# A change to a kernel

A Trainium2 kernel in Tile. Each change is traced through the code before it is run; then its result is given, and at the end why.

## The inputs

From the reference program:

~~~python
D_MODEL = 2048
BATCH = 1
SEQ = 256
DEPTH = 2
GRID_W = 64
N_BRANCH = 4
BRANCH_W = D_MODEL // N_BRANCH
SHORT_CONV = 3
HEAD_DIM = 64
N_Q_HEADS = BRANCH_W // HEAD_DIM
N_KV_HEADS = 2
KV_W = N_KV_HEADS * HEAD_DIM
Q_BLOCK = 128
ROPE_THETA = 10000.0
RWKV_N = 64
RWKV_H = BRANCH_W // RWKV_N
DECAY_LORA = 96
ICLR_LORA = 96
LONG_CONV = 31
RMS_EPS = 1e-6
GN_EPS = 64e-5
LN_EPS = 1e-5
SPLIT_SIZES = (
    BRANCH_W, BRANCH_W, BRANCH_W, BRANCH_W,
    BRANCH_W, KV_W, KV_W, BRANCH_W,
    BRANCH_W, BRANCH_W, BRANCH_W, BRANCH_W,
    BRANCH_W, BRANCH_W, BRANCH_W,
    N_BRANCH * D_MODEL,
)
P_IN = 13 * BRANCH_W + 2 * KV_W + N_BRANCH * D_MODEL
kernel_name = "bidir_parallel_hybrid_conv_gqa_rwkv7_conformer"
_first_inputs = setup_inputs
_narrow_inputs = setup_inputs
~~~

The reference program's inputs, by name, type and shape:

~~~text
x: float32 [1, 256, 2048]
norm_g: float32 [2, 2048]
w_in: float32 [2, 2048, 15104]
b_gate: float32 [2, 4, 2048]
conv_a_w: float32 [2, 3, 512]
q_norm_g: float32 [2, 64]
k_norm_g: float32 [2, 64]
w0: float32 [2, 2, 512]
w_lora_a: float32 [2, 2, 2048, 96]
w_lora_b: float32 [2, 2, 96, 512]
a0: float32 [2, 2, 512]
a_lora_a: float32 [2, 2, 2048, 96]
a_lora_b: float32 [2, 2, 96, 512]
mu_rkv: float32 [2, 2, 3, 512]
k_k: float32 [2, 512]
k_a: float32 [2, 512]
r_k: float32 [2, 8, 64]
gn_g: float32 [2, 512]
gn_b: float32 [2, 512]
dw_w: float32 [2, 31, 512]
dw_b: float32 [2, 512]
ln_g: float32 [2, 512]
ln_b: float32 [2, 512]
w_branch: float32 [2, 4, 512, 2048]
w_out: float32 [2, 2048, 2048]
final_norm_g: float32 [2048]
~~~

## The kernel

This version passes the check below. Parts that the changes do not touch are left out, as marked.

~~~python
import math
from contextlib import ExitStack, contextmanager
import numpy as np
import concourse.bass as bass
import concourse.tile as tile
from concourse import mybir
from concourse._compat import with_exitstack
F32 = mybir.dt.float32
F32R = mybir.dt.float32r
AF = mybir.ActivationFunctionType
ALU = mybir.AluOpType
AX = mybir.AxisListType
PSUM = bass.MemoryType.PSUM
DRAM = bass.MemoryType.DRAM
P = 128
D = 2048
S = 256
DEPTH = 2
W = 512
KT = D // P
NT = W // P
CH = 64
NCH = S // CH
LORA = 96
DECAY = math.exp(-0.5)
PAR = {}
# ... lines 27 to 32 left out
NPAR = _n
CST = {}
# ... lines 35 to 40 left out
NCST = _n
NKEEP = CST["bdones"]
C_A, C_B, C_C, C_D = 0, 2048, 2048 + 1280, 2048 + 1280 + 2048
C_G = 13 * W + 256
# ... lines 45 to 52 left out
    def hp(base, i):
        return [base + i * 64 + j for j in range(64)] + [base + (i + 4) * 64 + j for j in range(64)]
# ... lines 55 to 68 left out
TILES = tile_order()
SP, DVE, ACT = mybir.EngineType.SP, mybir.EngineType.DVE, mybir.EngineType.Activation
BR_ORDER = (0, 1, 3, 2)
def stream_order():
    t = lambda *names: [("B",) + x[:2] for n in names for x in TILES if x[0] in n]
    m = lambda br: [("M", br, g) for g in range(8)]
    return ([("L", j, 0) for j in range(3)] + t(("c_k", "c_r", "c_v"), ("k", "v"),
                                                ("q", "b_z", "a_cg", "a_x", "a_bg", "a_z"), ("d_gate", "d_val"))
            + [x for y in zip(m(0), m(1)) for x in y] + t(("d_z",)) + m(3) + t(("c_z",)) + m(2) + [("O", 0, g) for g in range(8)])
STREAM = stream_order()
NCHUNK = sum({"L": 2, "B": 2, "M": 5, "O": 4}[x[0]] for x in STREAM)
class Arena:
    U = 32
    RECENT = 6
    def __init__(self, ap, words):
        self.ap, self.n = ap, words // self.U
        self.when = np.zeros(self.n, np.int64)
        self.used = np.zeros(self.n, bool)
        self.live = {}
        self.tick = 0
        self.peak = 0
# ... lines 90 to 118 left out
    def free(self):
        return int((~self.used).sum()) * self.U
    def put(self, j, m):
        self.tick += 1
        self.used[j:j + m] = False
        self.when[j:j + m] = self.tick
class Side:
    def __init__(self, gen, at, lead):
        self.gen, self.at, self.lead, self.alive = gen, at, lead, True
        self.due = self.want = self.net = 0
        self.purse = self
class Engine:
    def __init__(self, k, name):
        self.k, self.name, self.real = k, name, getattr(k.tc.nc, name)
# ... lines 133 to 167 left out
    def __init__(self, k):
        for n in ("tensor", "vector", "scalar", "gpsimd", "sync"):
            setattr(self, n, Engine(k, n))
class Kern:
    AHEAD = 3
    FAR = 1
    INFL = 1.05
    RAW = 8
    BUSY = 1.2
    SLACK = 0.4
    LEAD = 1.7
    TWAIT = 24.0
    XSTEP = 1.0
    PARTS = 1
    LATE = 3.0
    LEAD_A = 2.0
    LEAD_B = 1.8
    LEAD_D = 1.0
    TAP = 1.0
    DMA = 2.5
    SLABS = 9
    ARENA = (32 + 474 + 32 + 8 - 8 + 16 - 64 + 128 + 16 + 6 - 88 - 16 - 8 - 16 - 32 * FAR - 32 * PARTS - 16) * 32
    def __init__(self, ctx, tc, io):
# ... lines 191 to 197 left out
        pool = lambda name, space=None: ctx.enter_context(
            tc.tile_pool(name=name, bufs=1, space=space) if space else tc.tile_pool(name=name, bufs=1))
        self.cst = pool("cst")
        self.wp = pool("wp")
# ... lines 202 to 207 left out
        self.arena = Arena(self.cst.tile([P, self.ARENA], F32, name="arena"), self.ARENA)
# ... lines 209 to 223 left out
        self.arena.live[id(ap)] = (ap, m, str(shape), j)
        return ap
    def room(self, words):
        e = self.cur
        e.want, e.net = 0, 0
        while self.arena.free() < words + 640 + sum(max(0, x.want - x.net) for x in self.side):
            yield 0.4
        e.want = words
    def f(self, *aps):
        for ap in aps:
            _, m, _, j = self.arena.live.pop(id(ap))
            self.arena.put(j, m)
            if self.cur:
                self.cur.purse.net -= m * Arena.U
    def slab(self, shape, dt=F32):
        self.n += 1
        return self.sp.tile(shape, dt, tag="slab", bufs=self.SLABS, name=f"slab_{self.n}")
    def scratch(self, shape):
        self.n += 1
        return self.dr.tile(shape, F32, name=f"scratch_{self.n}")
    def a1(self):
        return self.a([P, S])
    def psum(self, tag, bufs):
        self.n += 1
        return self.ps.tile([P, 512], F32, tag=tag, bufs=bufs, name=f"{tag}_{self.n}")
    def pside(self):
        self.ring = self.ring[1:] + [self.now + 1.5]
        return self.psum("sd", 4)
    def add(self, gen, lead=None):
        e = Side(gen, self.now, lead or self.LEAD)
        if self.cur:
            e.purse = self.cur.purse
        self.side.append(e)
        return e
    @contextmanager
    def rush(self):
        self.rushing = True
        with self.tc.high_priority():
            yield
        self.rushing = False
    def step(self, e):
        self.due = max(self.now, e.due)
        self.landed = 0.0
        self.cur = e
        c = next(e.gen, None)
        self.cur = None
        e.due = max(self.due, self.landed)
        if c is None:
            e.alive = False
            self.side.remove(e)
        else:
            e.at = self.now + c if c > 0 else e.due + self.SLACK
    def pump(self):
        for e in list(self.side):
            if e.at <= self.now and max(self.clk.values()) - self.now < e.lead and self.ring[-3] <= self.now:
                self.step(e)
    def drain(self, e):
        t = self.now
        e.lead = max(e.lead, self.LATE)
        while e.alive:
            if self.now > t + 300:
                raise RuntimeError(f"{e.gen.__name__} is stuck: {self.arena.free()} words free, "
                                   f"{[(x.gen.__name__, x.want, x.net, x.at) for x in self.side]}")
            self.now += 0.2
            self.pump()
    def consts(self):
        nc = self.nc
        self.c = self.cst.tile([P, NKEEP], F32, name="consts")
        k = lambda n, w: self.c[:, CST[n]:CST[n] + w]
        self.ident, self.ones = k("ident", P), k("ones", P)
        self.cos, self.sin = k("cos", S), k("sin", S)
        self.mlow, self.mup, self.scan, self.i64 = k("mlow", CH), k("mup", CH), k("scan", S), k("i64", CH)
        self.cen = k("cen", P)
        self.par = []
        for l in range(DEPTH):
            t = self.cst.tile([P, NPAR], F32, name=f"par{l}")
            self.par.append(t)
        e = self.cst.tile([P, 4], F32, name="eps")
        for i, v in enumerate((1e-6, 64e-5, 1e-5)):
            nc.gpsimd.memset(e[:, i:i + 1], v)
        self.e_rms, self.e_gn, self.e_ln = (e[:, i:i + 1] for i in range(3))
        def zeros(name, shape):
            t = self.cst.tile(shape, F32, name=name)
            nc.gpsimd.memset(t, 0.0)
            return t
        self.bd = {n: [zeros(f"bd{n}{i}", [P, *shape]) for i in range(m)] for n, m, shape in
                   (("T", 1, (NT * NCH, P)), ("X", 1, (NT * NCH, 32)), ("K", 1, (NCH, P)), ("E", 2, (4, 2, P)), ("M", 2, (2, P)), ("R", 2, (2, P)))}
        self.kz = zeros("kz", [P, 2, S])
        self.bdS = [zeros(f"bdS{i}", [P, P]) for i in range(4)]
        self.nS = 0
        self.rd = self.cst.tile([P, NT, NCH, CH], F32, name="rd")
    def pc(self, name, i=0):
        o = PAR[name] + i
        return self.par[self.l][:, o:o + 1]
    def stream(self):
        for l in range(DEPTH):
            for j in range(NCHUNK):
                yield self.io["w"][l, j]
    def wtile(self, tag, bufs, dt=F32):
        self.n += 1
        return self.wp.tile([P, 1024], dt, tag=tag, bufs=bufs, name=f"{tag}_{self.n}")
    def load(self):
        src = next(self.src, None)
        if src is None:
            return False
        raw = self.wtile("raw", 3 + self.FAR)
        with self.tc.high_priority():
            self.nc.sync.dma_start(raw, src)
        self.raws.append(raw)
        return True
    def fetch(self):
# ... lines 335 to 339 left out
        raw = self.raws.pop(0)
        hi = self.wtile("hi", 3, F32R)
        lo = self.wtile("lo", 2, F32R)
        with self.tc.high_priority():
            nc.scalar.activation(hi, raw, AF.Copy)
            nc.vector.tensor_tensor(lo, raw, hi.bitcast(F32), ALU.subtract)
        self.ready.append((hi, lo))
        return True
    def chunk(self):
        while len(self.ready) < self.AHEAD and self.fetch():
            pass
        return self.ready.pop(0)
    def passes(self, o, w, xs, first, last):
        nc = self.nc
        hi, lo = w
        for i, (c, x) in enumerate(xs):
            nc.tensor.matmul(o, hi[:, c * P:(c + 1) * P], x[:, 0, :], start=first and i == 0, stop=False)
            nc.tensor.matmul(o, hi[:, c * P:(c + 1) * P], x[:, 1, :], start=False, stop=False)
            self.pump()
        for i, (c, x) in enumerate(xs):
            nc.tensor.matmul(o, lo[:, c * P:(c + 1) * P], x[:, 0, :], start=False, stop=last and i == len(xs) - 1)
            self.pump()
    def wide(self, o, w, xs, first, last):
        nc = self.nc
        hi, lo = w
        for i, (c, x) in enumerate(xs):
            nc.tensor.matmul(o, hi[:, c * P:(c + 1) * P], x, start=first and i == 0, stop=False)
            self.pump()
        for i, (c, x) in enumerate(xs):
            nc.tensor.matmul(o[:, 0], lo[:, c * P:(c + 1) * P], x[:, 0, :], start=False, stop=last and i == len(xs) - 1)
            self.pump()
    def tile_b(self, src):
        self.tiles += 1
        o = self.psum(*(("mb", 1) if self.tiles == 4 else ("mg", 3))).rearrange("p (a t) -> p a t", a=2)
        for j in range(2):
            w = self.chunk()
            self.wide(o, w, [(k % 8, src[k // 4][:, k % 4]) for k in range(j * 8, j * 8 + 8)], j == 0, j == 1)
        return o
    def tile_branch(self, y):
        ps = self.psum("mb", 1)
        w = self.chunk()
        for j in range(2):
            self.passes(ps[:, j * S:(j + 1) * S], w, [(j * NT + k, y[:, k]) for k in range(NT)], True, True)
        return ps.rearrange("p (j t) -> p j t", j=2)
    def whole(self, out, ps):
        nc = self.nc
        with self.tc.high_priority():
            nc.scalar.activation(out, ps[:, 1], AF.Copy)
            nc.vector.tensor_tensor(out, ps[:, 0], out, ALU.add)
        return out
    def operand(self):
        return self.slab([P, 4, 2, S], F32R)
    def split(self, hi, lo, src, scale=1.0):
        nc = self.nc
        nc.scalar.activation(hi, src, AF.Copy, scale=scale)
        nc.vector.scalar_tensor_tensor(lo, src, scale, hi.bitcast(F32), ALU.mult, ALU.subtract)
    def new_rstd(self, sums):
        self.rbc = self.a([P, S], True)
        self.rsqrt(sums, 1.0 / D, self.e_rms, self.rbc)
    def first_x(self):
        nc = self.nc
        self.l = 0
        self.xT = [self.operand() for _ in range(4)]
        self.xs = [self.a([P, 4, S], True) for _ in range(4)]
        with self.tc.high_priority(), self.tc.manual_schedule(engines={SP, ACT, DVE}):
            nc.scalar.preload_act_table_set("natural_log")
            self.load()
            nc.sync.dma_start(self.par[0], self.io["par"][0])
            for g in range(4):
                nc.sync.dma_start(self.xs[g], self.io["xT"][:, 4 * g:4 * g + 4, :])
                if g == 1:
                    self.load()
            self.load()
            nc.sync.dma_start(self.c, self.io["cst"][:, :NKEEP])
            self.load()
            nc.sync.dma_start(self.par[1], self.io["par"][1])
            self.fetch()
            sq = None
            for g, xt in enumerate(self.xs):
                for j in range(4):
                    self.split(self.xT[g][:, j, 0, :], self.xT[g][:, j, 1, :], xt[:, j], self.pc("norm_g", 4 * g + j))
                if g == 1:
                    self.fetch()
            for g, xt in enumerate(self.xs):
                s = self.a([P, 4, S])
                nc.scalar.activation(s, xt, AF.Square)
                if g == 0:
                    sq = s
                    self.fetch()
                else:
                    nc.vector.tensor_tensor(sq, sq, s, ALU.add)
                    self.f(s)
            nc.vector.tensor_tensor(sq[:, 0:2], sq[:, 0:2], sq[:, 2:4], ALU.add)
            nc.vector.tensor_tensor(sq[:, 0], sq[:, 0], sq[:, 1], ALU.add)
            sums = self.pside()[:, :S]
            nc.tensor.matmul(sums, self.ones, sq[:, 0], start=True, stop=True)
            self.new_rstd(sums)
            self.f(sq)
# ... lines 438 to 453 left out
    def evac(self, out, ps):
        self.whole(out, ps)
        if self.raw:
            self.nc.vector.tensor_tensor(out, out, self.rbc, ALU.mult)
    def silu2(self, z):
        nc = self.nc
        s, y = self.a([P, S], True), self.a1()
        self.whole(y, z)
        nc.scalar.activation(s, y, AF.Tanh, scale=0.5)
        nc.vector.scalar_tensor_tensor(s, s, 1.0, y, ALU.add, ALU.mult)
        self.f(y)
        return s
    def finish(self, ys, i, y):
        self.split(ys[:, i, 0, :], ys[:, i, 1, :], y)
    def rsqrt(self, ps, scale, eps, out, made=None):
        nc = self.nc
        def after(i, prev, kind):
            self.tc.add_manual_dep(i.ins, prev.ins.name, mybir.DependencyInfo(kind, mybir.DependencyReason.DATA),
                                   reason="tables")
            return i
        sync, order = mybir.DependencyClass.Sync, mybir.DependencyClass.NoSync
        with self.tc.high_priority():
            if made:
                i = after(nc.scalar.preload_act_table_set("natural_log"), made, sync)
# ... lines 478 to 497 left out
    def parts(self, x):
        self.n += 1
        n = int(np.prod(x.shape[1:]))
        t = self.wp.tile([P, 2, 512], F32R, tag="part", bufs=self.PARTS, name=f"part_{self.n}")
        hi, lo = t[:, 0, :n], t[:, 1, :n]
        view = lambda a: a.rearrange("p (a t) -> p a t", a=x.shape[1]) if len(x.shape) > 2 else a
        self.nc.scalar.activation(view(hi), x, AF.Copy)
        self.nc.vector.tensor_tensor(view(lo), x, view(hi).bitcast(F32), ALU.subtract)
        return hi, lo
    def exact(self, ps, stationary, parts):
        hi, lo = parts
        self.nc.tensor.matmul(ps, stationary, hi, start=True, stop=False)
        return self.nc.tensor.matmul(ps, stationary, lo, start=False, stop=True)
    def head_rstd(self, x):
        nc = self.nc
        out = self.a1()
        nc.scalar.activation(out, x, AF.Square)
        parts = self.parts(out)
        yield 0
        ps = self.pside()[:, :S]
        self.rsqrt(ps, 1.0 / 64, self.e_rms, out, self.exact(ps, self.bdr, parts))
        yield 0
        return out
# ... lines 521 to 537 left out
        lo, hi = slice(0, 64), slice(64, 128)
# ... lines 539 to 602 left out
    def conv_d(self, acc, i, u):
        nc = self.nc
        w = lambda j: self.pc("dw_w", j * NT + i)
        a = acc[:, i]
        nc.vector.tensor_scalar(a, u[:, 0:S], w(0), self.dwb2[:, i:i + 1], ALU.mult, ALU.add)
        for j in range(1, 31):
            nc.vector.scalar_tensor_tensor(a, u[:, j:j + S], w(j), a, ALU.mult, ALU.add)
            yield self.TAP
        self.f(u)
# ... lines 612 to 655 left out
    def rwkv(self, rkv, tl, cz):
        nc = self.nc
        lo, hi = slice(0, 64), slice(64, 128)
# ... lines 659 to 661 left out
        for d in range(2):
# ... lines 663 to 815 left out
            for p in range(NT):
# ... lines 817 to 823 left out
                for half in range(2):
# ... lines 825 to 832 left out
                    def mm2(lhs, rhs, c0=0):
                        ps = self.pside()
                        for c in range(c0, 2):
                            a, b = cols[c]
                            self.blocks(ps[:, a:b], lhs(c), rhs[:, a:b], True, True)
                        return ps
                    j3 = self.a([P, w])
                    with self.rush():
                        nc.scalar.activation(j3, mm2(lambda c: bdt[:, 2 * half + c], qq[:, 0])[:, :w], AF.Copy)
                    yield 0
                    hs = self.a([P, 2, P])
                    c0 = int(first)
                    ps = mm2(lambda c: ex[:, 3, c], j3, c0)[:, :2 * P].rearrange("p (c n) -> p c n", c=2)
                    with self.rush():
                        nc.vector.tensor_tensor(hs[:, c0:, 0:CH], ps[:, c0:, 0:CH], rd[:, p, 2 * half + c0:2 * half + 2], ALU.add)
                        nc.vector.tensor_tensor(hs[:, c0, CH:], ps[:, c0, CH:], self.i64, ALU.add)
                    ls = self.a([P, w])
                    with self.rush():
                        nc.vector.tensor_tensor(ls, mm2(lambda c: mk[:, c], j3)[:, :w], qq[:, 1, :w], ALU.add)
                    self.f(j3)
                    yield 0
                    for c in range(2):
# ... lines 855 to 861 left out
                        if b - a == P:
                            bs = self.bdS[self.nS % 4]
                            self.nS += 1
                            with self.rush():
                                nc.scalar.activation(bs[lo, 0:CH], ps[lo, CH:P], AF.Copy)
                                nc.scalar.activation(bs[hi, CH:P], ps[hi, CH:P], AF.Copy)
                        nc.scalar.activation(y[:, t0:t0 + CH], ps[:, 0:CH], AF.Copy)
                        yield 0
                        if b - a == P:
                            ps = self.pside()
                            nc.tensor.transpose(ps[:, :P], bs, self.ident)
                            s0 = self.a([P, P])
                            with self.rush():
                                nc.scalar.activation(s0, ps[:, :P], AF.Copy, scale=dend[:, p, 2 * half + c:2 * half + c + 1])
                            yield 0
# ... lines 877 to 909 left out
    def blocks(self, o, w, x, start, stop):
        self.nc.tensor.matmul(o, w, x, start=start, stop=stop)
# ... lines 912 to 945 left out
        lo, hi = slice(0, 64), slice(64, 128)
# ... lines 947 to 970 left out
        nc.tensor.matmul(ps4[:, 2], vv[:, p, ts], self.cen, start=True, stop=True)
        nc.tensor.transpose(ps4[:, 3], al[:, p, ts], self.ident)
        for h, (dst, cols) in enumerate(((lo, slice(0, CH)), (hi, slice(CH, P)))):
            for j, src in enumerate((hi, lo)):
                nc.scalar.activation(ex[dst, j, :, CH:], ps4[src, 0:2, cols], AF.Copy)
            for c, src in enumerate((lo, hi)):
                nc.scalar.activation(ex[dst, 2:4, c, cols], ps4[src, 2:4, cols], AF.Copy)
            if h == 0:
                yield 0.6
        out.append((ex, mk, w))
        yield 0
    def layer(self, l):
        nc, io = self.nc, self.io
        self.l = l
        par = lambda n, w: self.par[l][:, PAR[n]:PAR[n] + w]
        self.n += 1
        dv = self.cst.tile([P, 24 + 8 + 8 + 4 + 4 + 4], F32, name=f"derived{l}")
        self.omu, self.w0h, self.a0h, self.kah, self.dwb2, self.gnb2 = (
            dv[:, a:b] for a, b in ((0, 24), (24, 32), (32, 40), (40, 44), (44, 48), (48, 52)))
        bg = self.cst.tile([P, 4 * KT], F32, name=f"b_gate{l}")
        nc.vector.tensor_scalar(bg, par("b_gate", 4 * KT), 0.5, None, ALU.mult)
        self.bgh, self.fng = bg, par("fng", KT)
        nc.vector.tensor_scalar(self.omu, par("mu", 24), -1.0, 1.0, ALU.mult, ALU.add)
        for o, n, w, f in ((self.w0h, "w0", 8, 0.5), (self.a0h, "a0", 8, 0.5), (self.kah, "k_a", 4, 0.5),
                           (self.dwb2, "dw_b", 4, 2.0), (self.gnb2, "gn_b", 4, 2.0)):
            nc.vector.tensor_scalar(o, par(n, w), f, None, ALU.mult)
        lt = [self.a([P, S], True) for _ in range(4)]
        tl = [[lt[0], lt[1]], [lt[3], lt[2]]]
        rkv = [self.a([P, NT, S + 2], True) for _ in range(3)]
        for u in rkv:
            nc.vector.memset(u[:, :, 0:1], 0.0)
            nc.vector.memset(u[:, :, S + 1:S + 2], 0.0)
        if l == 0:
            t = self.a([P, 2, P])
            nc.sync.dma_start(t, io["cst"][:, NKEEP:].rearrange("p (a n) -> p a n", a=2))
            rounded = self.cst.tile([P, 2, P], F32R, name="rounded")
            nc.scalar.activation(rounded, t, AF.Copy)
            self.f(t)
            self.bdr, self.permr = rounded[:, 0], rounded[:, 1]
        self.ys = [None] * 4
        self.merged = 0
        got = {}
        gens = [[] for _ in range(4)]
        acc = [None] * 8
        mT = []
        self.raw, self.hk = True, 0
        h = [self.operand() for _ in range(4)]
        norm = self.add(self.normalise(h))
        for n, (kind, a, i) in enumerate(STREAM):
            if n == self.RAW:
                self.drain(norm)
                self.f(self.rbc)
                self.raw, self.xT = False, h
            if kind == "L":
                ps = self.tile_b(self.xT)
                self.evac(lt[a], ps)
                nc.gpsimd.dma_start(lt[3][a * (P - LORA):(a + 1) * (P - LORA)], lt[a][LORA:])
                if a < 2:
                    nc.scalar.activation(lt[a][:LORA], lt[a][:LORA], AF.Tanh)
            elif kind == "B":
                self.tile_in(a, i, self.tile_b(self.xT), got, gens, rkv, tl)
            elif kind == "M":
                self.merge(l, a, i, acc, mT, gens[a])
                self.merged += i == 7
        self.project(l, mT)
    def tile_in(self, name, i, ps, got, gens, rkv, tl):
        nc = self.nc
        if name in ("c_r", "c_k", "c_v"):
            self.evac(rkv["rkv".index(name[2])][:, i, 1:S + 1], ps)
            if name == "c_v":
                self.cv = i
            if (name, i) == ("c_v", 1):
                self.cz = []
                gens[2].append(self.add(self.rwkv(rkv, tl, self.cz)))
        elif name in ("k", "v", "q", "a_cg", "a_bg"):
            got[name] = self.a([P, S], True)
            self.evac(got[name], ps)
            if name == "v":
                self.qz = []
                gens[1].append(self.add(self.branch_b(got.pop("k"), got.pop("v"), self.qz), self.LEAD_B))
        elif name == "b_z":
            self.qz.append((got.pop("q"), self.silu2(ps)))
        elif name == "a_x":
            u = got["a_u"] = self.a([P, S + 2], True)
            nc.vector.memset(u[:, 0:1], 0.0)
            nc.vector.memset(u[:, S + 1:S + 2], 0.0)
            x = self.whole(self.a1(), ps)
            nc.vector.tensor_tensor(u[:, 1:S + 1], got["a_cg"], x, ALU.mult)
            self.f(x)
            self.f(got.pop("a_cg"))
        elif name == "a_z":
            if i == 0:
                self.ys[0] = self.operand()
            gens[0].append(self.add(self.branch_a(self.ys[0], i, got.pop("a_u"), got.pop("a_bg"), self.silu2(ps)), self.LEAD_A))
        elif name == "d_gate":
            got[name] = self.a([P, S], True)
            self.whole(got[name], ps)
            nc.scalar.activation(got[name], got[name], AF.Tanh, scale=0.5)
        elif name == "d_val":
            if i == 0:
                self.dacc = self.a([P, NT, S], True)
                self.convs, self.dz = [], []
                gens[3].append(self.add(self.branch_d(self.dacc, self.convs, self.dz), self.LEAD_D))
            u = self.a([P, S + 30], True)
            nc.vector.memset(u[:, 0:15], 0.0)
            nc.vector.memset(u[:, S + 15:], 0.0)
            x = self.whole(self.a1(), ps)
            nc.vector.scalar_tensor_tensor(u[:, 15:S + 15], got["d_gate"], 1.0, x, ALU.add, ALU.mult)
            self.f(x, got.pop("d_gate"))
            self.convs.append(self.conv_d(self.dacc, i, u))
        elif name == "d_z":
            self.dz.append(self.silu2(ps))
        elif name == "c_z":
            self.cz.append(self.silu2(ps))
    def merge(self, l, br, g, acc, mT, gens):
        nc = self.nc
        first, last = br == BR_ORDER[0], br == BR_ORDER[-1]
        z = self.a([P, 2, S], True)
        for j in range(2):
            o = br * KT + 2 * g + j
            self.whole(z[:, j], self.tile_b(self.xT))
            nc.scalar.activation(z[:, j], z[:, j], AF.Tanh, scale=0.5, bias=self.bgh[:, o:o + 1])
        for e in gens:
            self.drain(e)
        psb = self.tile_branch(self.ys[br])
        if first:
            acc[g] = self.a([P, 2, S], True)
        with self.tc.high_priority():
            nc.vector.scalar_tensor_tensor(acc[g] if first else z, z, 1.0, psb, ALU.add, ALU.mult)
        if not first:
            nc.vector.tensor_tensor(acc[g], acc[g], z, ALU.add)
        self.f(z)
        if last:
            if g % 2 == 0:
                mT.append(self.operand())
            m, j = mT[-1], g % 2 * 2
            self.split(m[:, j:j + 2, 0, :], m[:, j:j + 2, 1, :], acc[g], 0.25)
            self.f(acc[g])
    def project(self, l, mT):
        nc, io = self.nc, self.io
        last = l == DEPTH - 1
        src = io["xT"] if l == 0 else self.x1
        if not last:
            self.x1 = self.dr.tile([P, KT, S], F32, name=f"x{l}")
            self.l = l + 1
        xT, xs, sq = [], [], None
        for g in range(8):
            kk = slice(2 * g, 2 * g + 2)
            xr = self.a([P, 2, S], True)
            nc.sync.dma_start(xr, src[:, kk])
            s = self.a([P, 2, S])
            if g < 7:
                for j in range(2):
                    ps = self.tile_b(mT)
                    for i in range(2):
                        nc.vector.tensor_tensor(xr[:, j], ps[:, i], xr[:, j], ALU.add)
                nc.scalar.activation(s, xr, AF.Square)
                if g == 0:
                    sq = s
                else:
                    nc.vector.tensor_tensor(sq, sq, s, ALU.add)
                    self.f(s)
            else:
                nc.vector.tensor_tensor(sq[:, 0], sq[:, 0], sq[:, 1], ALU.add)
                self.tc.keep_in_program_order(nc.scalar.preload_act_table_set("natural_log"))
                sums = self.pside()[:, :S]
                for j in range(2):
                    ps = self.tile_b(mT)
                    for i in range(2):
                        nc.vector.tensor_tensor(xr[:, j], ps[:, i], xr[:, j], ALU.add)
                    nc.scalar.activation(s[:, j], xr[:, j], AF.Square)
                    if j == 0:
                        nc.tensor.matmul(sums, self.ones, sq[:, 0], start=True, stop=False)
                for j in range(2):
                    nc.tensor.matmul(sums, self.ones, s[:, j], start=False, stop=j == 1)
                self.f(s)
            xs.append(xr)
            if last:
                for j in range(2):
                    nc.scalar.activation(xr[:, j], xr[:, j], AF.Copy, scale=self.fng[:, 2 * g + j:2 * g + j + 1])
                continue
            nc.sync.dma_start(self.x1[:, kk], xr)
            if g % 2 == 0:
                xT.append(self.operand())
            for j in range(2):
                k = 2 * g + j
                self.split(xT[-1][:, k % 4, 0, :], xT[-1][:, k % 4, 1, :], xr[:, j], self.pc("norm_g", k))
        self.new_rstd(sums)
        self.f(sq)
        self.xT, self.xs = xT, xs
        if not last:
            return
        for g in range(8):
            e = nc.gpsimd if g in (3, 6) else nc.vector
            e.tensor_tensor(xs[g], xs[g], self.rbc[:, None, :].to_broadcast([P, 2, S]), ALU.mult)
            (nc.sync if g % 2 else nc.scalar).dma_start(io["out"][:, 2 * g:2 * g + 2], xs[g])
    def run(self):
        self.src = self.stream()
        self.ready, self.raws = [], []
        self.tiles = 0
        self.consts()
        self.first_x()
        for l in range(DEPTH):
            self.layer(l)
@with_exitstack
def build(ctx: ExitStack, tc: tile.TileContext, io):
    Kern(ctx, tc, io).run()
def constants():
    c = np.zeros((P, NCST), np.float32)
    def put(name, a):
        c[:, CST[name]:CST[name] + a.shape[1]] = a
    i = np.arange(P)
    put("ident", np.eye(P))
    put("bdones", (i[:, None] // 64 == i[None, :] // 64) * 1.0)
    put("ones", np.ones((P, P)))
    perm = np.zeros((P, P))
    n = 16
    ang = np.zeros((P, S), np.float32)
    inv = (np.float32(10000.0) ** (-np.arange(n, dtype=np.float32) / np.float32(n))).astype(np.float32)
    t = np.arange(S)
    row, col = (t // 64).astype(np.float32), (t % 64).astype(np.float32)
    for m in range(P):
        b = m % 32
        if b < 16:
            perm[m + 16, m] = -1.0
        else:
            perm[m - 16, m] = 1.0
        ang[m] = (row if (m % 64) < 32 else col) * inv[b % 16]
    put("perm", perm)
    put("cos", np.cos(ang))
    put("sin", np.sin(ang))
    j = np.arange(CH)
    put("mlow", (j[None, :] < (i % 64)[:, None]) * 1.0)
    put("mup", ((i % 64)[:, None] <= j[None, :]) * 1.0)
    put("scan", np.broadcast_to((t % CH != 0) * 1.0, (P, S)))
    put("cen", np.eye(P) - (i[:, None] // 64 == i[None, :] // 64) / 64.0)
    put("i64", ((i % 64)[:, None] == j[None, :]) * 1.0)
    return c
def pack(inp):
    f = {k: np.asarray(v) for k, v in inp.items()}
    w_in = f["w_in"]
    par = np.empty((DEPTH, P, NPAR), np.float32)
    def put(l, name, a):
        a = a.reshape(-1, P)
        par[l, :, PAR[name]:PAR[name] + a.shape[0]] = a.T
    for l in range(DEPTH):
        put(l, "norm_g", f["norm_g"][l])
        put(l, "conv_a", f["conv_a_w"][l])
        put(l, "qg", np.concatenate([f["q_norm_g"][l]] * 2))
        put(l, "kg", np.concatenate([f["k_norm_g"][l]] * 2))
        put(l, "w0", f["w0"][l])
        put(l, "a0", f["a0"][l])
        put(l, "mu", f["mu_rkv"][l])
        for n in ("k_k", "k_a", "r_k", "gn_g", "gn_b", "dw_w", "dw_b", "ln_g", "ln_b"):
            put(l, n, f[n][l])
        put(l, "b_gate", f["b_gate"][l])
        put(l, "fng", f["final_norm_g"])
    w = np.empty((DEPTH, NCHUNK, P, 1024), np.float32)
    permb = np.concatenate([np.r_[i * 64:i * 64 + 64, (i + 4) * 64:(i + 4) * 64 + 64] for i in range(4)])
    colsof = {(n, i): c for n, i, c in TILES}
    def tiles(mat):
        n = mat.shape[1] // P
        return mat.reshape(2, 8, P, n, P).transpose(3, 0, 2, 1, 4).reshape(2 * n, P, 1024)
    for l in range(DEPTH):
        n = 0
        wl, al = f["w_lora_a"][l], f["a_lora_a"][l]
        R = P - LORA
        lora = [np.concatenate([m, al[0][:, j * R:(j + 1) * R]], 1) for j, m in enumerate((wl[0], wl[1], al[1]))]
        for kind, a, g in STREAM:
            c = slice(g * 256, (g + 1) * 256)
            if kind == "L":
                w[l, n:n + 2] = tiles(lora[a])
                n += 2
            elif kind == "B":
                w[l, n:n + 2] = tiles(w_in[l][:, colsof[a, g]])
                n += 2
            elif kind == "M":
                c0 = C_G + a * D + g * 256
                w[l, n:n + 4] = tiles(w_in[l][:, c0:c0 + 256])
                wb = f["w_branch"][l, a][:, c]
                wb = wb[permb] if a == 1 else wb
                w[l, n + 4] = wb.reshape(NT, P, 2, P).transpose(1, 2, 0, 3).reshape(P, 1024)
                n += 5
            else:
                w[l, n:n + 4] = tiles(f["w_out"][l][:, c])
                n += 4
        assert n == NCHUNK
    x = f["x"].reshape(S, D)
    lorab = np.stack([f["w_lora_b"], f["a_lora_b"]], 1).transpose(0, 2, 3, 1, 4)
    c = np.ascontiguousarray
    return {
        "xT": c(x.reshape(S, KT, P).transpose(2, 1, 0)),
        "cst": constants(),
        "par": par,
        "w": w,
        "lorab": c(lorab),
    }
def kernel(**inputs):
    import concourse.bacc as _bacc
    import concourse.tile as _tile
    from concourse.bass_utils import run_bass_kernel_spmd as _run
    nc = _bacc.Bacc("TRN2", target_bir_lowering=False, num_devices=1)
    arrays = pack(inputs)
    io = {k: nc.dram_tensor(k, v.shape, mybir.dt.from_np(v.dtype), kind="ExternalInput").ap() for k, v in arrays.items()}
    io["out"] = nc.dram_tensor("out_0_dram", (P, KT, S), F32, kind="ExternalOutput").ap()
    with _tile.TileContext(nc, schedule_with_timeline_sim=True) as tc:
        build(tc, io)
    r = _run(nc, [arrays], core_ids=[0])
    out = r.results[0]["out_0_dram"]
    return np.ascontiguousarray(out.transpose(2, 1, 0)).reshape(1, S, D)
~~~

## The check

Each version is built for the chip and then run in the instruction-level simulator with its race detector on. The run must end, and the outputs must be finite and agree with the reference within bounds. A version can fail by a data race, a semaphore race, a deadlock, NaN or inf, wrong values, a read of memory that it has not written, or a refusal by the build. The simulator fills memory that was never written with NaN and refuses most reads of bytes that still belong to an earlier tile. Tile gives a tile its slot at its first write; tiles of one tag take their slots in the order in which the code first writes them, while other ready work may be reordered; a deadlock over slots is found when the kernel is built.

## Change 1, to the kernel above

~~~diff
--- before.py
+++ after.py
@@ -1170,8 +1170,9 @@
         self.tiles = 0
         self.consts()
         self.first_x()
-        for l in range(DEPTH):
-            self.layer(l)
+        with self.tc.manual_schedule(engines={mybir.EngineType.PE}):
+            for l in range(DEPTH):
+                self.layer(l)
 @with_exitstack
 def build(ctx: ExitStack, tc: tile.TileContext, io):
     Kern(ctx, tc, io).run()
~~~

### Trace

1. The single hunk is in `run`. The loop `for l in range(DEPTH): self.layer(l)` moves inside `with self.tc.manual_schedule(engines={mybir.EngineType.PE})`. No tile, tag, shape, index or operand changes. What changes is the freedom to reorder TensorE instructions traced by both layers: tile matmuls on `mg` (3) and `mb` (1), side work on `sd` (4), readers of `hi` (3), `lo` (2), `part` (`PARTS = 1`) and `slab` (9).

2. Is the call legal? `first_x` already uses `self.tc.manual_schedule(engines={SP, ACT, DVE})`, and that context closes before the new one opens. `EngineType.PE` is TensorE's name in the Trainium skill's "Architecture" page. The contexts do not nest, so form is no concern.

3. Can values or races change? Data edges are still traced from the same accesses. In `wide`, the first matmul has `start=first and i == 0` and later ones do not. Side matmuls emitted by `pump` go to other PSUM tiles, and live tiles do not share a bank. The clearing of written-bits therefore stays inside each tile's own bank. The arithmetic is unchanged.

4. The question is progress. A fixed PE order stops at the first instruction that cannot start. A cycle needs a PE instruction that waits for a slot whose release needs a later PE instruction.

5. `lo`, first trips: `first_x` calls `fetch` three times, giving `lo` 0, 1 and 2 with 2 slots. `lo` 2 waits for the readers of `lo` 0, which are the last eight matmuls of the first `wide` call in layer 0. That write is on DVE, which is manually ordered there. The adds on `sq` follow it, and `nc.tensor.matmul(sums, self.ones, sq[:, 0], ...)` follows those. So `sums` needs a TensorE matmul written after it.

6. Does the new context close that loop? The `sums` matmul is traced before the context opens. If order holds only between instructions inside it, layer 0 chunk 0 can run first, since its raw operand `xT` was split before the third fetch. If the context also orders against earlier PE work, the cycle is complete: `sums`, `sq`, `lo` 2, chunk 0, `sums`. The printed lines do not settle this, so it remains a possible failure.

7. `lo`, middle trip: `chunk` fetches until three are ready, so the write for chunk n+2 is traced before chunk n's matmuls. It waits for chunk n's low pass. DVE is not manually ordered in `layer`, so only that write waits, and its PE readers come later. The last chunks run out of source. No cycle here.

8. `mb` and `mg`: tile 4 takes `mb`, and its `evac` or `whole` is written before another `mb` user. In `merge`, `psb` is consumed at once by `scalar_tensor_tensor`. Each `mg` tile is evacuated directly after `tile_b`. These releases precede the next reuse in program order.

9. `sd`: in `project`, `sums` lives over two `tile_b` calls. `merge` drained every branch generator and `drain(norm)` ended normalisation, so the printed `side` users are gone and four slots suffice. In `mm2` the copy or add follows at once.

10. `part` has one slot. `head_rstd` runs `parts = self.parts(out)`, then `yield 0`, then `self.exact(ps, self.bdr, parts)`. Between write and read another generator may be stepped and make the next part. Say A writes part k and yields, and B writes part k+1 and yields. Part k+1 cannot get the slot until A's `exact` has read part k.

11. Can B's `exact` be written first? `pump` tests each generator with its own `e.lead`: 1.7 by default, `LEAD_B` 1.8, `LEAD_D` 1.0, and `drain` raises one to `LATE` 3.0. When the engine clocks lie 1.0 to 1.8 ahead, a D generator is held and B is stepped. During a drain, only the drained generator has 3.0. Nothing in `parts` guards against another outstanding pair.

12. Follow that order. On the PE queue, B's `exact` stands ahead of A's `exact`. B's waits for part k+1, which waits for release of part k, which waits for A's `exact` behind it. With PE in written order the scheduler cannot issue A's first. Whether `branch_d` and `rwkv` call `parts` across a yield lies in omitted lines, so the overlap is not certain.

13. `slab`: four `xT` and four `h` make 8 of 9; later four `h`, one branch operand and four `mT` make 9; `project` holds four `mT` and four `xT`. These counts fit written order, subject to omitted branch allocations.

14. Weighing: values and races stay closed by unchanged data edges. The two progress hazards are steps 6 and 12. Each is found while building. A pass would need order limited to the context and no inversion over `part` in either layer. The forecast is a slot deadlock, held with moderate confidence.

Verdict before the run: it deadlocks (chance of passing: 38 in 100).

### Result

The version passed the check.

## Why change 1 passed

A near version deadlocked:

~~~text
DeadlockException: Deadlock detected!
Tile raw_29_278 (needed by I-279, InstDMACopy from kernel.py::165) is waiting for a slot of tag 'raw' of pool 'wp' (bufs=4); all of that tag's slots are held by raw_22_228, raw_26_256, raw_7_124, raw_8_127.
Tile lo_14_172 (needed by I-174, InstTensorTensor from kernel.py::165) is waiting for a slot of tag 'lo' of pool 'wp' (bufs=2); all of that tag's slots are held by lo_10_131, lo_12_151.
Tile hi_23_230 (needed by I-232, InstActivation from kernel.py::165) is waiting for a slot of tag 'hi' of pool 'wp' (bufs=3); all of that tag's slots are held by hi_11_150, hi_13_171, hi_9_130.
[cut]
~~~

From that version to this one:

~~~diff
--- before.py
+++ after.py
@@ -1169,7 +1169,7 @@
         self.ready, self.raws = [], []
         self.tiles = 0
+        self.consts()
+        self.first_x()
         with self.tc.manual_schedule(engines={mybir.EngineType.PE}):
-            self.consts()
-            self.first_x()
             for l in range(DEPTH):
                 self.layer(l)
~~~

The tightest place is the join between `first_x` and `layer`. `first_x` makes three `hi`/`lo` pairs, but `lo` has 2 slots. The third `lo` needs the readers of the first: chunk 0's low pass, written later in `layer`. DVE is in written order inside `first_x`, so the adds on `sq` stand behind that third `lo` write, and `nc.tensor.matmul(sums, self.ones, sq[:, 0], start=True, stop=True)` needs those adds. Chunk 0 must therefore run before `sums`, against written order.

It can. `self.first_x()` stays above the `with`, so `sums` is not in the fixed PE list. Chunk 0 needs only `hi_9`, `lo_10` and `xT[0]`, `xT[1]`, whose splits precede the third `fetch` on DVE.

The near version put `self.first_x()` inside the `with`. Its message shows the third write, `lo_14_172`, waiting while `lo_10_131` and `lo_12_151` hold the slots. `hi_23_230` waits behind `hi_9_130`, `hi_11_150` and `hi_13_171`, and `raw_29_278` waits in turn. The message does not name `sums`; the cycle through it follows from the code. The deciding rule, that only instructions traced inside the context are ordered, comes from the code together with the two runs.

On a chip. No chip run of this version is shown, and a pass in the simulator leaves that open.

The trace in hindsight. Step 6 built the right cycle, then left it as "a possible failure" because "the printed lines do not settle this". The shape of `first_x` hinted at the answer: DVE is manual only in its own `with`. That suggests an order local to the block but does not prove it; the two runs together bear it out. The matching near fault is this cycle, which the passing version lacks because `sums` is outside.

Steps 10 to 12 supplied the second ground for the deadlock forecast. They assumed from unequal leads that two generators would hold parts across a `yield` and write their `exact` calls in reverse. No printed trip showed two such holders at once, and step 12 said so. The build found no such deadlock, so the passing version does not have that fault in this trace; another set of leads is not run. Step 14 then counted two unproven hazards as moderate confidence. The counts in steps 5 and 13 (third `lo` on 2 slots, 9 slabs) hold.

To carry over. When an engine is put under `manual_schedule`, check which prefetched tiles with fewer slots than fetches are released by that engine's later work, and whether any instruction of that engine that must run after that release is written earlier inside the same context.
